# A change to a kernel

A Trainium2 kernel in raw Bass. Each change is traced through the code before it is run; then its result is given, and at the end why.

## The inputs

From the reference program:

~~~python
D_MODEL = 1024
BATCH = 1
SEQ = 128
DEPTH = 2
DEC_BATCH = 1
DEC_SEQ = 256
PAST_LEN = 128
GRID_W = 64
N_EVEN = (DEPTH + 1) // 2
N_ODD = DEPTH // 2
NORM_EPS = 1e-6
ROPE_THETA = 10000.0
Q_BLOCK = 128
A_HEADS = 8
A_KV_HEADS = 2
A_DIM = 64
A_GROUP = A_HEADS // A_KV_HEADS
B_HEADS = 8
B_DIM = 64
B_WIDTH = B_HEADS * B_DIM
DECAY_LORA = 64
ICLR_LORA = 64
GATE_LORA = 128
B_COLS = 3 * B_WIDTH + DECAY_LORA + ICLR_LORA + GATE_LORA
LNX_EPS = 64e-5
C_HEADS = 4
C_DIM = 128
C_WIDTH = C_HEADS * C_DIM
CONV_W = 3
CHUNK = 64
D_HEADS = 4
D_DIM = 64
D_VDIM = 128
D_QK = D_HEADS * 2 * D_DIM
D_V = D_HEADS * D_VDIM
EVEN_COLS = A_HEADS * A_DIM + 2 * A_KV_HEADS * A_DIM + B_COLS
EVEN_OUT = A_HEADS * A_DIM + B_WIDTH
ODD_COLS = 4 * C_WIDTH + 4 * C_HEADS + 2 * D_QK + D_V
ODD_OUT = C_WIDTH + D_V
N_EXPERTS = 64
TOP_K = 6
N_GROUPS = 8
TOPK_GROUPS = 4
EXPERT_FF = 256
SHARED_FF = 256
ROUTED_SCALE = 1.0
MOE_BLOCK = 128
kernel_name = 'hybrid_prefix_diffusion_step'
~~~

The reference program's inputs, by name, type and shape:

~~~text
x_prompt: float32 [1, 128, 1024]
x_sample: float32 [1, 256, 1024]
cache_attn_k: float32 [1, 1, 2, 128, 64]
cache_attn_v: float32 [1, 1, 2, 128, 64]
state_rwkv: float32 [1, 1, 2, 8, 64, 64]
state_delta: float32 [1, 1, 2, 4, 128, 128]
cache_diff_k: float32 [1, 1, 4, 2, 128, 64]
cache_diff_v: float32 [1, 1, 4, 128, 128]
c: float32 [1, 1024]
c_ctx: float32 [1024]
mod_w: float32 [2, 1024, 6144]
mod_b: float32 [2, 6144]
norm1_g: float32 [2, 1024]
norm2_g: float32 [2, 1024]
ev_w_in: float32 [1, 1024, 2560]
ev_w_out: float32 [1, 1024, 1024]
a_qn: float32 [1, 64]
a_kn: float32 [1, 64]
b_mu: float32 [1, 1792]
b_w0: float32 [1, 2, 512]
b_w2: float32 [1, 2, 64, 512]
b_a0: float32 [1, 2, 512]
b_a2: float32 [1, 2, 64, 512]
b_g2: float32 [1, 128, 512]
b_kk: float32 [1, 512]
b_ka: float32 [1, 512]
b_rk: float32 [1, 8, 64]
b_lnx_w: float32 [1, 512]
b_lnx_b: float32 [1, 512]
od_w_in: float32 [1, 1024, 3600]
od_w_out: float32 [1, 1024, 1024]
c_conv: float32 [1, 3, 1536]
c_A_log: float32 [1, 2, 4]
c_dt_bias: float32 [1, 2, 4]
c_onorm: float32 [1, 128]
d_qn: float32 [1, 64]
d_kn: float32 [1, 64]
d_lambda: float32 [1, 4, 64]
d_subln: float32 [1, 128]
router_w: float32 [2, 1024, 64]
router_bias: float32 [2, 64]
exp_w_gate: float32 [2, 64, 1024, 256]
exp_w_up: float32 [2, 64, 1024, 256]
exp_w_down: float32 [2, 64, 256, 1024]
sh_w_gate: float32 [2, 1024, 256]
sh_w_up: float32 [2, 1024, 256]
sh_w_down: float32 [2, 256, 1024]
~~~

## The kernel

This version passes the check below. Parts that the changes do not touch are left out, as marked.

~~~python
import math
from contextlib import ExitStack
import numpy as np
import concourse.bass as bass
from concourse import mybir
F32 = mybir.dt.float32
BF16 = mybir.dt.bfloat16
I32 = mybir.dt.int32
ALU = mybir.AluOpType
ACT = mybir.ActivationFunctionType
AX = mybir.AxisListType
P = 128
D = 1024
J = D // P
TILES = 3
NTOK = TILES * P
LAYERS = 2
EXPERTS = 64
FF = 256
GROUPS = 8
TOP_GROUPS = 4
TOP_K = 6
HEAD = 64
EVEN_COLS = 2560
ODD_COLS = 3600
EVEN_BLOCKS = [(0, 512), (512, 768), (768, 1280), (1280, 1792), (1792, 2304), (2304, 2560)]
ODD_BLOCKS = [(0, 512), (512, 1024), (1024, 1536), (1536, 2048), (2048, 2064), (2064, 2576), (2576, 3088),
              (3088, 3600)]
XB = 768
XR, XK, XV, XW, XG = 768, 1280, 1792, 2304, 2432
CQ, CK, CV, CZ, CAB, DQ, DV = 0, 512, 1024, 1536, 2048, 2064, 3088
DECAY = math.exp(-0.5)
LAM_INIT = 0.8 - 0.6 * math.exp(-0.3 * 1)
SLOTS = 128
NOWHERE = 4096
RING = 6
SLOT = 2048
LEVELS = 7
CONSTS = ["ident", "ones", "strict0", "incl0", "strict1", "incl1", "cum_incl0", "cum_excl0", "cum_incl1",
          "cum_excl1", "prev", "next", "both", "from_prev", "from_next", "slot_index"] + [f"join{k}" for k in range(LEVELS)]
NCOL = 80
# ... lines 42 to 84 left out
    def add(srcs):
        g = group[-1] + 1 if group else 0
        for s in srcs:
            pieces.append(s)
            group.append(g)
# ... lines 90 to 108 left out
def build(nc, w, outs):
    with ExitStack() as ctx:
        def sb(name, shape):
            return ctx.enter_context(nc.sbuf_tensor(name, shape, F32))
        sems = {}
        def sem(*name):
            n = "_".join(str(x) for x in name)
            if n not in sems:
                sems[n] = ctx.enter_context(nc.semaphore(n))
            return sems[n]
# ... lines 119 to 133 left out
        bank = [ctx.enter_context(nc.psum_tensor(f"bank{i}", [P, 512], F32)) for i in range(8)]
        wt_dram = nc.dram_tensor("routing_rows", [LAYERS, EXPERTS, NTOK], F32).ap()
        C = {n: consts[:, i * P:(i + 1) * P] for i, n in enumerate(CONSTS)}
# ... lines 137 to 143 left out
        def region(*sizes, at=0):
            got = []
            for n in sizes:
                got.append((at, n))
                at += n
            assert at <= 21200, at
            return [arena[:, a:a + n] for a, n in got]
        def hregion(a, n):
            return hT[:, :, :].rearrange("p j n -> p (j n)")[:, a:a + n]
        def heads(ap, n):
            return ap.rearrange("p (h d) -> p h d", h=n)
        def along(ap, n):
            return ap.unsqueeze(len(ap.shape)).broadcast_to(list(ap.shape) + [n])
        pieces, group, loops = weight_pieces(w)
        def slot(n):
            return ring[:, n % RING, :]
        def piece_value(n):
            return 16 * (n // RING + 1)
# ... lines 162 to 169 left out
        MEMBERS = ("pe", "act", "dve")
        def phase_end(me, eng, n):
            eng.drain().then_inc(sem("phase_done", me), 1)
            for other in MEMBERS:
                if other != me:
                    eng.wait_ge(sem("phase_done", other), n)
        def proj_of(l):
            cols = EVEN_COLS if l % 2 == 0 else ODD_COLS
            return arena[:, 0:TILES * cols].rearrange("p (t n) -> p t n", t=TILES), TILES * cols
        def projected(l, t, a, b, src):
            dst, src = proj_of(l)[0][:, t, a:b], src[:, 0:b - a]
            if l % 2 == 0 and a == 0:
                return (dst.rearrange("p (j k d) -> p k j d", j=4, k=2), src.rearrange("p (k j d) -> p k j d", j=4, k=2))
            return dst, src
        squares = arena[:, 0:J * NTOK].rearrange("p (j n) -> p j n", j=J)
        def wait_slot_free(sp, n):
            m = n - RING
            for l in range(LAYERS):
                if loops[l] <= m < loops[l] + 3 * EXPERTS:
                    e, k = divmod(m - loops[l], 3)
                    sp.wait_ge(sem("down_used" if k == 2 else "gate_up_used"), EXPERTS * l + e + 1)
                    return
            if m >= 0:
                sp.wait_ge(sem("ring_released"), group[m] + 1)
        def load_experts(sp, l):
            n0 = loops[l]
            def load(k, e):
                src = w[("exp_w_gate", "exp_w_up", "exp_w_down")[k % 3]]
                c = 2 if k % 3 == 2 else J
                sp.dma_start(slot(n0 + k).rearrange("p (c k) -> p c k", c=c),
                             src[l, bass.ds(e, 1)].rearrange("e (p c) n -> (e p) c n", c=c))\
                    .then_inc(sem("ring_loaded", (n0 + k) % RING), 16)
# ... lines 202 to 225 left out
        RWKV_UNITS = [(0, 0), (0, 1), (1, 0), (2, 1), (2, 0), (1, 1)]
        DELTA_STEPS = [[(0, 0), (0, 1)], [(1, 0), (2, 1)], [(2, 0), (1, 1)]]
        RWKV_KEEPS = (0, 1, 2, 3)
        DELTA_KEEPS = (0, 1)
# ... lines 230 to 251 left out
            def qk(self, t):
                return self.proj[:, t, self.base:self.base + 64 * self.nh]
            def unit(self, u):
                t, h = divmod(u, 8)
                kt = 1 if t == 0 else 3
                if self.even:
                    return t, kt, h % 4, 64 * (h // 4), 0, h // 4
                return t, kt, h // 2, 64 * (h % 2), h // 2, h // 2
            def values(self, t, kt, vh):
                if t > 0 and kt == 0:
                    return self.vc[:, vh, :]
                src = 0 if t == 0 else kt
                return self.proj[:, src, self.vbase + vh * self.vd:self.vbase + (vh + 1) * self.vd]
        attention = [Attention(l) for l in range(LAYERS)]
        class Inverse:
            def __init__(self, nt, off, t, tt, m1):
                four = lambda aps: [a.rearrange("p (h n) -> p h n", h=4) if len(a.shape) == 2 else a for a in aps]
                self.nt, self.off, self.t, self.tt, self.m1 = nt, four(off), four(t), four(tt), four(m1)
            def sem(self, name, g):
                return sem("inverse", name, g)
# ... lines 272 to 333 left out
        g_idx = g_idx.bitcast(I32)
        g_overflow = g_flag.bitcast(I32)[0:1, 0:1]
        y_load = [arena[:, a:a + 6144].rearrange("p (k n) -> p k n", k=TOP_K) for a in (0, g_at)]
        x_rows = [nc.dram_tensor(f"token_rows_{l}", [NTOK, D], F32).ap() for l in range(LAYERS)]
        y_rows = [nc.dram_tensor(f"choice_rows_{l}", [TOP_K * NTOK, D], F32).ap() for l in range(LAYERS)]
        class Turn:
            def __init__(self, l, e, i=None):
                self.l, self.e, self.i, self.b = l, e, i, e % 2
                n = loops[l] + 3 * e
                self.gate, self.up, self.down = n, n + 1, n + 2
            def count(self, back=0):
                n = EXPERTS * self.l + self.e + 1 - back
                return n if self.i is None else self.i * 2 + n
            def dmas(self, before=0):
                n = 16 * ((EXPERTS * self.l + self.e) // 2 + 1 - before)
                return n if self.i is None else self.i * 16 + n
            def column(self):
                return slice(self.e, self.e + 1) if self.i is None else bass.ds(self.i * 2 + self.e, 1)
            def loaded(self, eng, n):
                v = piece_value(n)
                eng.wait_ge(sem("ring_loaded", n % RING), v if self.i is None else self.i * 16 + v)
        def each_expert(eng, l, step):
            for e in (0, 1):
                step(Turn(l, e))
            with eng.Fori(0, EXPERTS // 2 - 2) as i:
                for e in (2, 3):
                    step(Turn(l, e, i))
            for e in (EXPERTS - 2, EXPERTS - 1):
                step(Turn(l, e))
        def after(turn):
            return Turn(turn.l, turn.e + 1, turn.i)
        def before(turn):
            return Turn(turn.l, turn.e - 1, turn.i)
        def choices(l, t):
            return 16 * ((2, 1)[t % 2] * l + t // 2 + 1)
        row_banks = (4, 5, 6, 7, 0, 1)
        N = EXPERTS
        DENSE_PE = [(("gu_ready",), 2 * N), (("down_done",), 2 * N)]
        SPARSE_PE = [(("xt_ready",), N), (("ht_ready",), N)]
        DENSE_ACT = [(("gate_silu",), 2 * N)]
        SPARSE_ACT = [(("xt_saved_a",), N), (("ht_saved",), N), (("slots_saved_a",), N), (("slot_silu",), N)]
        DENSE_DVE = [(("gu_saved",), 2 * N), (("hid_ready",), 2 * N)]
        SPARSE_DVE = [(("xt_saved_b",), N), (("slot_hidden",), N), (("slots_saved_b",), N), (("choices_summed",), TILES)]
        DENSE_POOL = [(("rows_loaded", b), 8 * N) for b in range(2)]
        SPARSE_POOL = [((n, b), 8 * N) for n in ("gathered", "scattered") for b in range(2)] +\
                      [(("choices_loaded", 0), 32), (("choices_loaded", 1), 16)]
        def by_load(eng, l, dense, sparse, dense_counts, sparse_counts):
            overflow = eng.value_load(g_overflow, min_val=0, max_val=1)
            with eng.If(overflow > 0):
                dense(l)
                for name, n in sparse_counts:
                    eng.sem_inc(sem(*name), n)
            with eng.Else():
                sparse(l)
                for name, n in dense_counts:
                    eng.sem_inc(sem(*name), n)
        @block.tensor
        def _(pe):
            phase = [0]
            used = [0]
            def mm(out, lhsT, rhs, start=True, stop=True, **kw):
                return nc.tensor.matmul(out, lhsT, rhs, start=start, stop=stop, **kw)
            def end_phase():
                phase[0] += 1
                phase_end("pe", pe, phase[0])
            def loaded(n):
                pe.wait_ge(sem("ring_loaded", n % RING), piece_value(n))
            def rows(n, per, width):
                return slot(n)[:, 0:per * width].rearrange("p (c k) -> p c k", c=per)
# ... lines 403 to 415 left out
            def norm(n):
                pe.wait_ge(sem("squares_ready"), n)
                for c in range(J):
                    last = mm(bank[1][:, 0:NTOK], C["ones"], squares[:, c, :], c == 0, c == J - 1)
                last.then_inc(sem("sumsq_ready"), 1)
# ... lines 421 to 466 left out
            def attend(l):
                A = attention[l]
# ... lines 469 to 478 left out
                def scores(u):
                    t, kt, qc, p0, kc, _ = A.unit(u)
                    if u == 0:
                        pe.wait_ge(sem("parts_loaded"), 64 * l + 32)
                        pe.wait_ge(sem("qT_saved"), TILES * l + TILES)
                        pe.wait_ge(sem("kT_saved"), TILES * l + TILES)
                    if u >= 2:
                        pe.wait_ge(sem("p_ready"), 24 * l + u - 1)
                    rhs = (A.kctx[p0:p0 + 64, kc, :] if kt == 1 else A.klat[p0:p0 + 64, kc, :, :])
                    mm(bank[u % 2][:, 0:kt * P], A.qt[p0:p0 + 64, t, qc, :], rhs).then_inc(sem("s_ready"), 1)
                def turn(u):
                    _, kt, *_ = A.unit(u)
                    pe.wait_ge(sem("p_ready"), 24 * l + u + 1)
                    if u >= 2:
                        pe.wait_ge(sem("pT_saved"), 24 * l + u - 1)
                    for k in range(kt):
                        last = nc.tensor.transpose(bank[2 + u % 2][:, k * P:(k + 1) * P],
                                                   A.p[:, u % 2, k * P:(k + 1) * P], C["ident"])
                    last.then_inc(sem("pT_ready"), 1)
                def weigh(u):
                    t, kt, _, _, _, vh = A.unit(u)
                    g, r = divmod(u, A.per_bank)
                    pe.wait_ge(sem("pT_saved"), 24 * l + u + 1)
                    if r == 0 and g >= 2:
                        pe.wait_ge(sem("o_saved"), 3 * l + g - 1)
                    for k in range(kt):
                        last = mm(bank[4 + g % 2][:, r * A.vd:(r + 1) * A.vd], A.pt[:, u % 2, k * P:(k + 1) * P],
                                  A.values(t, k, vh), k == 0, k == kt - 1)
                    last.then_inc(sem("o_ready"), 1)
# ... lines 508 to 692 left out
            def router(l):
# ... lines 694 to 710 left out
                for t in range(TILES):
                    for s in range(t):
                        mm(bank[2][:, 64 * t:64 * t + 64], C["ones"], m_t0[:, s, :], s == 0, False)
                    mm(bank[2][:, 64 * t:64 * t + 64], C["strict0"], m_t0[:, t, :], t == 0, True)
                for t in range(TILES):
# ... lines 716 to 731 left out
            def gate_up(gate, up, half):
                for w_, b in ((gate, 6), (up, 7)):
                    for c in range(J):
                        last = mm(bank[b][:, 0:NTOK], w_[:, c, half::2], hT[:, c, :], c == 0, c == J - 1)
                return last
            def down(wd, half, hid, opens):
                for t in range(TILES):
                    for b in range(2):
                        last = mm(bank[2 * t + b][:, :], hid[:, t * P:(t + 1) * P], wd[:, half, b * 512:(b + 1) * 512],
                                  opens, True, skip_group_check=True)
                return last
            def dense(l):
                q0 = 2 * (EXPERTS + 1) * l + 2
                n0 = loops[l]
                with pe.Fori(0, EXPERTS // 2) as i:
                    for e in range(2):
# ... lines 748 to 758 left out
                        pe.wait_ge(sem("hid_ready"), i * 4 + (q + 1))
                        down(dn, 0, x_h[0], False).then_inc(sem("down_done"), 1)
                        pe.wait_ge(sem("hid_ready"), i * 4 + (q + 2))
                        down(dn, 1, x_h[1], False).then_inc(sem("down_done"), 1)
                        pe.drain().then_inc(sem("down_used"), 1)
                pe.drain().then_inc(sem("y_sums_ready"), 1)
            def sparse(l):
                pe.drain().then_inc(sem("y_sums_ready"), 1)
                pe.wait_ge(sem("y_sums_saved"), 6 * (l + 1))
                def turn_tokens(x):
                    pe.wait_ge(sem("gathered", x.b), x.dmas())
                    if x.l or x.e:
                        pe.wait_ge(sem("xt_saved_a"), x.count(1))
                        pe.wait_ge(sem("xt_saved_b"), x.count(1))
                    for c in range(J):
                        last = nc.tensor.transpose(bank[c // 4][:, (c % 4) * P:(c % 4 + 1) * P],
                                                   g_x[x.b][:, c * P:(c + 1) * P], C["ident"])
                    last.then_inc(sem("xt_ready"), 1)
                def hidden(x):
                    pe.wait_ge(sem("xt_saved_a"), x.count())
                    pe.wait_ge(sem("xt_saved_b"), x.count())
                    x.loaded(pe, x.gate)
                    x.loaded(pe, x.up)
                    if x.count(2) is not None and (x.l or x.e >= 2):
                        pe.wait_ge(sem("slot_hidden"), x.count(2))
                    for o, n in ((0, x.gate), (FF, x.up)):
                        for c in range(J):
                            last = mm(bank[2 + x.b][:, o:o + FF], g_xt[x.b][:, c, :], rows(n, J, FF)[:, c, :], c == 0,
                                      c == J - 1)
                    last.then_inc(sem("gate_up_used"), 1)
                def turn_hidden(x):
                    pe.wait_ge(sem("slot_hidden"), x.count())
                    if x.l or x.e:
                        pe.wait_ge(sem("ht_saved"), x.count(1))
                    for c in range(2):
                        last = nc.tensor.transpose(bank[4][:, c * P:(c + 1) * P], g_h[x.b][:, c::2], C["ident"])
                    last.then_inc(sem("ht_ready"), 1)
                def output(x):
                    pe.wait_ge(sem("ht_saved"), x.count())
                    x.loaded(pe, x.down)
                    if x.l or x.e:
                        pe.wait_ge(sem("slots_saved_a"), x.count(1))
                        pe.wait_ge(sem("slots_saved_b"), x.count(1))
                    for half in range(2):
                        for c in range(2):
                            last = mm(bank[5 + half][:, :], g_ht[x.b][:, c, :],
                                      rows(x.down, 2, D)[:, c, 512 * half:512 * (half + 1)], c == 0, c == 1)
                    last.then_inc(sem("down_used"), 1)
                def step(x):
                    hidden(x)
                    if x.e + 1 < EXPERTS:
                        turn_tokens(after(x))
                    turn_hidden(x)
                    if x.e:
                        output(before(x))
                turn_tokens(Turn(l, 0))
                each_expert(pe, l, step)
                output(Turn(l, EXPERTS - 1))
            def experts(l):
                q0 = 2 * (EXPERTS + 1) * l
                n = first[l]["shared"]
                gate, up, dn = (rows(n, J, FF), rows(n + 1, J, FF), rows(n + 2, 2, D))
                loaded(n)
                loaded(n + 1)
                gate_up(gate, up, 0).then_inc(sem("gu_ready"), 1)
                pe.wait_ge(sem("gu_saved"), q0 + 1)
                gate_up(gate, up, 1).then_inc(sem("gu_ready"), 1)
                pe.drain().then_inc(sem("ring_released"), 1)
                loaded(n + 2)
                pe.wait_ge(sem("hid_ready"), q0 + 1)
                down(dn, 0, x_h[0], True).then_inc(sem("down_done"), 1)
                pe.wait_ge(sem("hid_ready"), q0 + 2)
                down(dn, 1, x_h[1], False).then_inc(sem("down_done"), 1)
                pe.drain().then_inc(sem("ring_released"), 1)
                by_load(pe, l, dense, sparse, DENSE_PE, SPARSE_PE)
                pe.wait_ge(sem("y_sums_saved"), 6 * (l + 1))
                pe.wait_ge(sem("y_total_ready"), l + 1)
                for k in range(6):
                    t, half = divmod(k, 2)
                    for i in range(4):
                        last = nc.tensor.transpose(bank[k][:, i * P:(i + 1) * P], x_y[:, t, 4 * half + i::J], C["ident"])
                    last.then_inc(sem("yT_ready"), 1)
                end_phase()
# ... lines 842 to 854 left out
        def _(act):
            phase = [0]
            chain = [0]
            def link(ins):
                chain[0] += 1
                ins.then_inc(sem("act_chain"), 1)
                act.wait_ge(sem("act_chain"), chain[0])
            def f(out, in_, func, **kw):
                return nc.scalar.activation(out, in_, func, **kw)
            def rsqrt(ap, scale, eps):
                link(f(ap, ap, ACT.Ln, scale=scale, bias=eps))
                return f(ap, ap, ACT.Exp, scale=-0.5)
            def end_phase():
                phase[0] += 1
                phase_end("act", act, phase[0])
            def load(out, in_, s):
                act.dma_start(out, in_).then_inc(s, 16)
            def rows_of(ap, n=P):
                return ap.unsqueeze(0).broadcast_to([n] + list(ap.shape))
# ... lines 874 to 891 left out
            def norm(n):
                if n == 1:
                    act.wait_ge(sem("x_loaded"), 16)
                else:
                    act.wait_ge(sem("x_ready"), n - 1)
                f(squares, xT[:, :, :], ACT.Square).then_inc(sem("squares_ready"), 1)
                act.wait_ge(sem("sumsq_ready"), n)
                link(f(rstd[:, :], bank[1][:, 0:NTOK], ACT.Ln, scale=1.0 / D, bias=eps6))
                f(rstd[:, :], rstd[:, :], ACT.Exp, scale=-0.5).then_inc(sem("rstd_ready"), 1)
            def projection(l):
                proj, _ = proj_of(l)
                k = 0
                for a, b in (EVEN_BLOCKS if l % 2 == 0 else ODD_BLOCKS):
                    for t in range(TILES):
                        if k % 2 == 1:
                            act.wait_ge(sem("proj_ready"), 18 * l + k + 1)
                            nc.scalar.copy(*projected(l, t, a, b, bank[k % 6])).then_inc(sem("proj_saved", 1), 1)
                        k += 1
                end_phase()
            def load_cached(l):
                A = attention[l]
# ... lines 913 to 925 left out
            def conv_silu():
                for t in range(TILES):
                    act.wait_ge(sem("conv_done"), t + 1)
                    f(conv_exp(t), proj1[:, t, 0:1536], ACT.Exp, scale=-1.0).then_inc(sem("conv_exp_ready"), 1)
            def attend(l):
                A = attention[l]
# ... lines 932 to 967 left out
            def invert(inv, n, groups=(0, 1)):
                for k in range(1, LEVELS):
                    for g in groups:
                        act.wait_ge(inv.sem("m_ready", g), 6 * n + k)
                        nc.scalar.copy(inv.m1[g], bank[g][:, :].rearrange("p (h n) -> p h n", h=4))\
                            .then_inc(inv.sem("m_saved", g), 1)
# ... lines 974 to 1042 left out
            def output_projection(l):
                act.wait_ge(sem("mixed_ready"), l + 1)
                for k in (0, 2, 4):
                    t, half = divmod(k, 2)
                    act.wait_ge(sem("mixedT_ready"), 6 * l + k + 1)
                    nc.scalar.copy(hT[:, 4 * half:4 * half + 4, t * P:(t + 1) * P], heads(bank[k][:, :], 4))\
                        .then_inc(sem("mixedT_saved", 0), 1)
                end_phase()
            def router(l):
                for k in (0, 2, 4):
                    act.wait_ge(sem("rows_ready"), 6 * l + k + 1)
                    nc.scalar.copy(x_y[:, k // 2, 0:512], bank[row_banks[k]][:, :]).then_inc(sem("rows_saved_a"), 1)
                act.wait_ge(sem("rows_saved_a"), 3 * (l + 1))
                act.wait_ge(sem("rows_saved_b"), 3 * (l + 1))
                load(x_rows[l].rearrange("(t p) d -> p t d", t=TILES), x_y, sem("rows_stored"))
                act.wait_ge(sem("logits_ready"), l + 1)
                f(m_sc, heads(bank[2][:, 0:192], 3), ACT.Exp, scale=-1.0).then_inc(sem("logit_exps"), 1)
                act.wait_ge(sem("routingT_saved"), l + 1)
                load(wt_dram[l], m_wt[0:EXPERTS, :], sem("routing_stored"))
                end_phase()
            def silu(half, q, l, i=None):
                v = lambda n: n if i is None else i * 4 + n
                act.wait_ge(sem("gu_ready"), v(q + 1))
                if i is not None or l:
                    act.wait_ge(sem("gu_saved"), v(q - 1))
                f(x_e[half], bank[6][:, 0:NTOK], ACT.Silu).then_inc(sem("gate_silu"), 1)
            def save_sums(l):
                act.wait_ge(sem("y_sums_ready"), l + 1)
                for k in (0, 2, 4):
                    nc.scalar.copy(x_y[:, k // 2, 0:512], bank[k][:, :]).then_inc(sem("y_sums_saved"), 1)
            def dense(l):
                q0 = 2 * (EXPERTS + 1) * l + 2
                with act.Fori(0, EXPERTS // 2) as i:
                    for e in range(2):
                        for half in range(2):
                            silu(half, q0 + 2 * e + half, l, i)
                save_sums(l)
            def sparse(l):
                save_sums(l)
                def tokens(x):
                    act.wait_ge(sem("xt_ready"), x.count())
                    if x.l or x.e >= 2:
                        act.wait_ge(sem("gate_up_used"), x.count(2))
                    nc.scalar.copy(g_xt[x.b][:, 0:4, :], heads(bank[0][:, :], 4)).then_inc(sem("xt_saved_a"), 1)
                def step(x):
                    act.wait_ge(sem("gate_up_used"), x.count())
                    if x.l or x.e >= 2:
                        act.wait_ge(sem("slot_hidden"), x.count(2))
                    f(g_s[x.b], bank[2 + x.b][:, 0:FF], ACT.Silu).then_inc(sem("slot_silu"), 1)
                    if x.e + 1 < EXPERTS:
                        tokens(after(x))
                    act.wait_ge(sem("ht_ready"), x.count())
                    if x.l or x.e >= 2:
                        act.wait_ge(sem("down_used"), x.count(2))
                    nc.scalar.copy(g_ht[x.b], heads(bank[4][:, 0:2 * P], 2)).then_inc(sem("ht_saved"), 1)
                    if x.e:
                        save(before(x))
                def save(x):
                    act.wait_ge(sem("down_used"), x.count())
                    if x.l or x.e >= 2:
                        act.wait_ge(sem("scattered", x.b), x.dmas(1))
                    nc.scalar.copy(g_y[x.b][:, 0:512], bank[5][:, :]).then_inc(sem("slots_saved_a"), 1)
                tokens(Turn(l, 0))
                each_expert(act, l, step)
                save(Turn(l, EXPERTS - 1))
            def experts(l):
                nc.scalar.preload_act_table(ACT.Silu)
                act.wait_ge(sem("rows_stored"), 16 * (l + 1))
                q0 = 2 * (EXPERTS + 1) * l
                silu(0, q0, l)
                silu(1, q0 + 1, l)
                by_load(act, l, dense, sparse, DENSE_ACT, SPARSE_ACT)
                nc.scalar.preload_act_table_set("natural_log_exp_and_others")
                end_phase()
# ... lines 1117 to 1142 left out
        def _(dve):
            phase = [0]
            chain = [0]
            def link(ins):
                chain[0] += 1
                ins.then_inc(sem("dve_chain"), 1)
                dve.wait_ge(sem("dve_chain"), chain[0])
            def tt(out, a, b, op):
                return nc.vector.tensor_tensor(out, a, b, op)
            def ts(out, a, s1, op0, s2=None, op1=None):
                if op1 is None:
                    return nc.vector.tensor_scalar(out, a, s1, None, op0)
                return nc.vector.tensor_scalar(out, a, s1, s2, op0, op1)
            def stt(out, a, s, b, op0, op1):
                return nc.vector.scalar_tensor_tensor(out=out, in0=a, scalar=s, in1=b, op0=op0, op1=op1)
            def total(out, a, op=ALU.add, **kw):
                return nc.vector.tensor_reduce(out, a, AX.X, op, **kw)
            def copy(out, a):
                return nc.vector.tensor_copy(out, a)
            def recip(ap):
                return nc.vector.reciprocal(ap, ap)
            def sigmoid_of(ap):
                link(ts(ap, ap, 1.0, ALU.add))
                return recip(ap)
            def end_phase():
                phase[0] += 1
                phase_end("dve", dve, phase[0])
            def modulation(l):
                if l == 0:
                    dve.wait_ge(sem("cond_exps"), 1)
                    link(sigmoid_of(cond_exp[:, :, :]))
                    tt(cond[:, :, :], cond[:, :, :], cond_exp[:, :, :], ALU.mult).then_inc(sem("cond_ready"), 1)
                end_phase()
                link(tt(mods[:, :, :, :].rearrange("p s j c -> p (s j) c"),
                        bank[0][:, 0:96].rearrange("p (k c) -> p k c", c=2),
                        along(mod_b[:, l, :, :].rearrange("p s j -> p (s j)"), 2), ALU.add))
                for which, s in ((0, 1), (1, 4)):
                    link(stt(mods[:, s, :, :], mods[:, s, :, :], 1.0, along(gains[:, l, which, :], 2), ALU.add, ALU.mult))
            def norm(n):
                l, which = divmod(n - 1, 2)
                if n == 1:
                    dve.wait_ge(sem("x_loaded"), 16)
                dve.wait_ge(sem("rstd_ready"), n)
                link(tt(squares, xT[:, :, :], rstd[:, :].unsqueeze(1).broadcast_to([P, J, NTOK]), ALU.mult))
                for j in range(J):
                    for c, a, b in ((0, 0, P), (1, P, NTOK)):
                        last = ts(hT[:, j, a:b], squares[:, j, a:b], mods[:, 3 * which + 1, j, c:c + 1], ALU.mult,
                                  mods[:, 3 * which, j, c:c + 1], ALU.add)
                last.then_inc(sem("h_ready"), 1)
            def projection(l):
                proj, _ = proj_of(l)
                k = 0
                for a, b in (EVEN_BLOCKS if l % 2 == 0 else ODD_BLOCKS):
                    for t in range(TILES):
                        if k % 2 == 0:
                            dve.wait_ge(sem("proj_ready"), 18 * l + k + 1)
                            copy(*projected(l, t, a, b, bank[k % 6])).then_inc(sem("proj_saved", 0), 1)
                        k += 1
                end_phase()
                dve.wait_ge(sem("params_loaded"), 128 * l + 16 * 8)
            def token_shift():
                tmp = attention[0].t1[:, 0:448]
                for b in range(4):
                    dve.wait_ge(sem("near_ready"), b + 1)
                    for t in range(TILES):
                        x = proj0[:, t, XB + 448 * b:XB + 448 * (b + 1)]
                        link(stt(tmp, bank[3 * (b % 2) + t][:, 0:448], 0.5, x, ALU.mult, ALU.subtract))
                        link(tt(tmp, tmp, r_mu[:, 448 * b:448 * (b + 1)], ALU.mult))
                        link(tt(x, x, tmp, ALU.add))
                    dve.drain().then_inc(sem("near_saved"), 1)
# ... lines 1213 to 1232 left out
            def attend(l):
                A = attention[l]
# ... lines 1235 to 1327 left out
            def rwkv():
# ... lines 1329 to 1333 left out
                link(recip(th))
                ts(th, th, -2.0, ALU.mult, 1.0, ALU.add).then_inc(sem("lora_ready"), 1)
                wide = lambda ap: ap.unsqueeze(1).broadcast_to([P, TILES, 512])
                kk = proj0[:, :, 0:512]
# ... lines 1338 to 1420 left out
            def delta():
# ... lines 1422 to 1439 left out
                link(tt(d_g, d_g, td(params[:, 6144:6152]), ALU.mult))
                ts(d_g, d_g, -1.0, ALU.mult).then_inc(sem("g_ready"), 1)
                link(sigmoid_of(d_beta))
                link(ts(d_neg, d_beta, -1.0, ALU.mult))
# ... lines 1444 to 1534 left out
            def router(l):
# ... lines 1536 to 1552 left out
                above, equal = (a.rearrange("p (t i j) -> p t i j", t=TILES, i=GROUPS) for a in m_rank)
                tt(above, gj, gi, ALU.is_gt)
                link(tt(equal, gj, gi, ALU.is_equal))
                link(tt(equal, equal, lower_index.unsqueeze(1).broadcast_to([P, TILES, GROUPS, GROUPS]), ALU.mult))
                link(tt(above, above, equal, ALU.add))
                link(total(heads(sel, TILES), above))
                link(ts(sel, sel, float(TOP_GROUPS), ALU.is_lt))
                link(ts(pen, sel, 1.0, ALU.subtract, 1e30, ALU.mult))
                mk = m_mk.rearrange("p t e -> p (t e)").rearrange("p (k e) -> p k e", e=8)
                link(tt(mk, bi, along(sel, 8), ALU.mult))
# ... lines 1563 to 1567 left out
                def scan(t):
                    return nc.vector.tensor_tensor_scan(m_cum[:, t, :], C["ones"][:, 0:EXPERTS], m_eq[:, t, :], 0.0,
                                                        ALU.mult, ALU.add)
                for t in range(TILES):
                    ts(m_t0[:, t, :], m_mk[:, t, :], best[:, t, TOP_K - 1:TOP_K], ALU.is_gt)
                    last = ts(m_eq[:, t, :], m_mk[:, t, :], best[:, t, TOP_K - 1:TOP_K], ALU.is_equal)
                link(last)
                for t in range(TILES):
                    scan(t)
                room = m_small[:, 96:99]
                link(total(room, m_t0))
                link(ts(room, room, -1.0, ALU.mult, float(TOP_K), ALU.add))
                for t in range(TILES):
                    last = ts(m_cum[:, t, :], m_cum[:, t, :], room[:, t:t + 1], ALU.is_le)
                link(last)
                link(tt(m_eq, m_eq, m_cum, ALU.mult))
# ... lines 1584 to 1586 left out
                link(total(norm_, m_w))
                link(ts(norm_, norm_, 1e-20, ALU.add))
                link(recip(norm_))
                tt(m_w, m_w, along(norm_, EXPERTS), ALU.mult).then_inc(sem("routing_ready"), 1)
# ... lines 1591 to 1596 left out
                chosen_from = m_sc
                link(ts(chosen_from, m_cum, 1.0, ALU.subtract, float(NTOK), ALU.mult))
                copy(g_tab[:, :, :, 0], token_col.unsqueeze(1).broadcast_to([P, TILES, EXPERTS]))
                copy(g_tab[:, :, :, 1], along(tile_cols, EXPERTS))
                copy(g_tab[:, :, :, 2], chosen_from)
                link(copy(g_tab[:, :, :, 3], m_w))
                link(tt(m_w, m_w, g_tab[:, :, :, 3], ALU.subtract))
                link(copy(g_tab[:, :, :, 4], m_w))
                link(tt(m_w, m_w, g_tab[:, :, :, 4], ALU.subtract))
                link(copy(g_tab[:, :, :, 5], m_w))
                dve.wait_ge(sem("places_ready"), l + 1)
                link(stt(g_pos, heads(bank[2][:, 0:192], TILES), 1.0, m_t0, ALU.add, ALU.mult))
                link(ts(g_pos, g_pos, 1.0, ALU.subtract))
                most = m_small[:, 102:103]
                link(total(most, bank[2][:, 192:256], ALU.max))
                link(ts(g_overflow, most[0:1, :], float(SLOTS), ALU.is_gt))
                dve.drain().then_inc(sem("table_ready"), 1)
                groups = EXPERTS // 4
                dve.wait_ge(sem("table_ready"), l + 1)
                dve.sem_inc(sem("one_hot_used"), 2)
                with dve.Fori(0, groups // 2) as i:
                    for b in range(2):
                        dve.wait_ge(sem("one_hot_used"), i * 2 + ((groups + 2) * l + b + 1))
                        for q in range(4):
                            for t in range(TILES):
                                last = ts(g_one[b][:, q, t, :], C["slot_index"],
                                          g_pos[:, t, bass.ds(i * 8 + (4 * b + q), 1)], ALU.is_equal)
                        last.then_inc(sem("one_hot_ready"), 1)
# ... lines 1625 to 1628 left out
                link(tt(src, src, picks[:, 1, :], ALU.add))
                link(ts(src, src, float(NOWHERE), ALU.add))
                copy(g_rows[:, 0, :], src)
                link(tt(dst, src, picks[:, 2, :], ALU.add))
# ... lines 1633 to 1640 left out
            def hidden_half(half, q, l, i=None, e=0):
                v = lambda n: n if i is None else i * 4 + n
                dve.wait_ge(sem("gate_silu"), v(q + 1))
                if i is not None or l:
                    dve.wait_ge(sem("down_done"), v(q - 1))
                tt(x_h[half], bank[7][:, 0:NTOK], x_e[half], ALU.mult).then_inc(sem("gu_saved"), 1)
                dve.wait_ge(sem("gu_saved"), v(q + 1))
                if i is None:
                    dve.drain().then_inc(sem("hid_ready"), 1)
                    return
                if half == 0:
                    dve.wait_ge(sem("rows_loaded", e), i * 16 + 16 * (l * EXPERTS // 2 + 1))
                tt(x_h[half], x_h[half], x_bc[e], ALU.mult).then_inc(sem("hid_ready"), 1)
            def save_sums(l):
                dve.wait_ge(sem("y_sums_ready"), l + 1)
                for k in (1, 3, 5):
                    copy(x_y[:, k // 2, 512:1024], bank[k][:, :]).then_inc(sem("y_sums_saved"), 1)
            def dense(l):
                q0 = 2 * (EXPERTS + 1) * l + 2
                with dve.Fori(0, EXPERTS // 2) as i:
                    for e in range(2):
                        for half in range(2):
                            hidden_half(half, q0 + 2 * e + half, l, i, e)
                save_sums(l)
                dve.wait_ge(sem("y_sums_saved"), 6 * (l + 1))
            def sparse(l):
                save_sums(l)
                def tokens(x):
                    dve.wait_ge(sem("xt_ready"), x.count())
                    if x.l or x.e >= 2:
                        dve.wait_ge(sem("gate_up_used"), x.count(2))
                    copy(g_xt[x.b][:, 4:8, :], heads(bank[1][:, :], 4)).then_inc(sem("xt_saved_b"), 1)
                def save(x):
                    dve.wait_ge(sem("down_used"), x.count())
                    if x.l or x.e >= 2:
                        dve.wait_ge(sem("scattered", x.b), x.dmas(1))
                    copy(g_y[x.b][:, 512:1024], bank[6][:, :]).then_inc(sem("slots_saved_b"), 1)
                def step(x):
                    dve.wait_ge(sem("slot_silu"), x.count())
                    if x.l or x.e >= 2:
                        dve.wait_ge(sem("ht_ready"), x.count(2))
                    stt(g_h[x.b], bank[2 + x.b][:, FF:2 * FF], g_w[:, x.column()], g_s[x.b], ALU.mult, ALU.mult)\
                        .then_inc(sem("slot_hidden"), 1)
                    if x.e + 1 < EXPERTS:
                        tokens(after(x))
                    if x.e:
                        save(before(x))
                tokens(Turn(l, 0))
                each_expert(dve, l, step)
                save(Turn(l, EXPERTS - 1))
                dve.wait_ge(sem("y_sums_saved"), 6 * (l + 1))
                for t in range(TILES):
                    dve.wait_ge(sem("choices_loaded", t % 2), choices(l, t))
                    for k in range(TOP_K):
                        link(tt(x_y[:, t, :], x_y[:, t, :], y_load[t % 2][:, k, :], ALU.add))
                    dve.drain().then_inc(sem("choices_summed"), 1)
            def experts(l):
                q0 = 2 * (EXPERTS + 1) * l
                hidden_half(0, q0, l)
                hidden_half(1, q0 + 1, l)
                by_load(dve, l, dense, sparse, DENSE_DVE, SPARSE_DVE)
                dve.drain().then_inc(sem("y_total_ready"), 1)
                for k in range(6):
                    t, half = divmod(k, 2)
                    c = min(t, 1)
                    dve.wait_ge(sem("yT_ready"), 6 * l + k + 1)
                    for i in range(4):
                        j = 4 * half + i
                        x = xT[:, j, t * P:(t + 1) * P]
                        last = stt(x, bank[k][:, i * P:(i + 1) * P], mods[:, 5, j, c:c + 1], x, ALU.mult, ALU.add)
                last.then_inc(sem("x_ready"), 1)
                dve.wait_ge(sem("x_ready"), 2 * l + 2)
                end_phase()
# ... lines 1714 to 1726 left out
        def _(pool):
            def masked_parts(inv, n, groups=(0, 1)):
                for k in range(LEVELS):
                    mask = C[f"join{k}"].unsqueeze(1).broadcast_to([P, 4, P])
                    for g in groups:
                        if k == 0:
                            pool.wait_ge(inv.sem("nt_ready", g), n + 1)
                            if n:
                                pool.wait_ge(inv.sem("m_ready", g), 6 * n)
                        elif k == 1:
                            pool.wait_ge(inv.sem("t_ready", g), 7 * n + 1)
                        else:
                            pool.wait_ge(inv.sem("m_ready", g), 6 * n + k - 1)
                        nc.gpsimd.tensor_tensor(inv.off[g], inv.nt[g], mask, ALU.mult)\
                            .then_inc(inv.sem("off_ready", g), 1)
            def dense(l):
                q0 = 2 * (EXPERTS + 1) * l
                with pool.Fori(0, EXPERTS // 2) as i:
                    for e in range(2):
                        pool.wait_ge(sem("hid_ready"), i * 4 + max(q0 + 2 * e, 1))
                        pool.dma_start(x_bc[e], wt_dram[l, bass.ds(i * 2 + e, 1), :].broadcast_to([P, NTOK]))\
                            .then_inc(sem("rows_loaded", e), 16)
            def sparse(l):
                def index(x, k):
                    c = g_idx[:, 2 * k + x.b:2 * k + x.b + 1]
                    nc.gpsimd.tensor_copy(c, g_rows[:, k, x.column()])
                    pool.drain()
                    return bass.IndirectOffsetOnAxis(ap=c, axis=0)
                def gather(x):
                    if x.l or x.e >= 2:
                        pool.wait_ge(sem("gathered", x.b), x.dmas(1))
                        pool.wait_ge(sem("xt_ready"), x.count(2))
                    i = index(x, 0)
                    nc.gpsimd.indirect_dma_start(g_x[x.b], None, x_rows[l], i, bounds_check=NTOK - 1,
                                                 oob_is_err=False).then_inc(sem("gathered", x.b), 16)
                def scatter(x):
                    if x.l or x.e >= 2:
                        pool.wait_ge(sem("scattered", x.b), x.dmas(1))
                    pool.wait_ge(sem("slots_saved_a"), x.count())
                    pool.wait_ge(sem("slots_saved_b"), x.count())
                    i = index(x, 1)
                    nc.gpsimd.indirect_dma_start(y_rows[l], i, g_y[x.b], None, bounds_check=TOP_K * NTOK - 1,
                                                 oob_is_err=False).then_inc(sem("scattered", x.b), 16)
                def step(x):
                    if x.e + 2 < EXPERTS:
                        gather(Turn(x.l, x.e + 2, x.i))
                    scatter(x)
                gather(Turn(l, 0))
                gather(Turn(l, 1))
                each_expert(pool, l, step)
                for b in range(2):
                    pool.wait_ge(sem("scattered", b), 8 * EXPERTS * (l + 1))
                for t in range(TILES):
                    if t >= 2:
                        pool.wait_ge(sem("choices_summed"), TILES * l + t - 1)
                    pool.dma_start(y_load[t % 2], y_rows[l].rearrange("(k t p) d -> t p k d", k=TOP_K, t=TILES)[t])\
                        .then_inc(sem("choices_loaded", t % 2), 16)
            def experts(l):
                pool.wait_ge(sem("routing_stored"), 16 * (l + 1))
                pool.wait_ge(sem("rows_stored"), 16 * (l + 1))
                pool.wait_ge(sem("phase_done", "dve"), 8 * l + 7)
                by_load(pool, l, dense, sparse, DENSE_POOL, SPARSE_POOL)
            for u in range(len(RWKV_UNITS)):
                masked_parts(r_inverse, u)
            experts(0)
            for n in range(len(DELTA_STEPS)):
                masked_parts(d_inverse, len(RWKV_UNITS) + n)
            experts(1)
_PLAIN = ["mod_w", "ev_w_in", "ev_w_out", "a_qn", "a_kn", "b_mu", "b_w0", "b_w2", "b_a0", "b_a2", "b_g2", "b_kk", "b_ka",
          "b_rk", "b_lnx_w", "b_lnx_b", "od_w_in", "od_w_out", "c_conv", "c_A_log", "c_dt_bias", "c_onorm", "d_qn",
          "d_kn", "d_lambda", "d_subln", "router_w", "router_bias", "exp_w_gate", "exp_w_up", "exp_w_down",
          "sh_w_gate", "sh_w_up", "sh_w_down"]
_OUTS = {"yT": (P, J, NTOK), "k_a": (P, 128), "v_a": (P, 128), "state_r": (P, 2, 4, 64), "state_d": (P, 2, 4, 128),
         "k_d": (P, 512), "v_d": (P, 512)}
def kernel(**inputs):
# ... lines 1802 to 1818 left out
    lay["rope"] = rope_rows().reshape(2, P, 2, HEAD).transpose(1, 0, 2, 3)
    nc = _bacc.Bacc("TRN2", target_bir_lowering=False, num_devices=1)
    arrays, aps = {}, {}
    for n, a in lay.items():
        a = _np.ascontiguousarray(a)
        arrays[f"in_{n}"] = a
        aps[n] = nc.dram_tensor(f"in_{n}", a.shape, _mybir.dt.from_np(a.dtype), kind="ExternalInput").ap()
    outs = {n: nc.dram_tensor(f"out_{n}", s, _mybir.dt.float32, kind="ExternalOutput").ap() for n, s in _OUTS.items()}
# ... lines 1827 to 1829 left out
    y = got["yT"].reshape(D, NTOK).T
    return (y[None, :P], y[None, P:],
            got["k_a"].reshape(P, 2, 64).transpose(1, 0, 2)[None, None],
            got["v_a"].reshape(P, 2, 64).transpose(1, 0, 2)[None, None],
            got["state_r"].reshape(2, 64, 2, 4, 64).transpose(2, 3, 0, 4, 1).reshape(1, 1, 2, 8, 64, 64),
            got["state_d"].transpose(1, 2, 0, 3)[None, None],
            got["k_d"].reshape(P, 4, 2, 64).transpose(1, 2, 0, 3)[None, None],
            got["v_d"].reshape(P, 4, P).transpose(1, 0, 2)[None, None])
~~~

## The check

Each version is built for the chip and then run in the instruction-level simulator with its race detector on. The run must end, and the outputs must be finite and agree with the reference within bounds. A version can fail by a data race, a semaphore race, a deadlock, NaN or inf, wrong values, a read of memory that it has not written, or a refusal by the build. The simulator fills memory that was never written with NaN and refuses most reads of bytes that still belong to an earlier tile.

## Change 1, to the kernel above

~~~diff
--- before.py
+++ after.py
@@ -1609,7 +1609,7 @@
                 link(ts(g_pos, g_pos, 1.0, ALU.subtract))
                 most = m_small[:, 102:103]
                 link(total(most, bank[2][:, 192:256], ALU.max))
-                link(ts(g_overflow, most[0:1, :], float(SLOTS), ALU.is_gt))
+                link(ts(g_overflow, most[0:1, :], float(SLOTS if l else 0), ALU.is_gt))
                 dve.drain().then_inc(sem("table_ready"), 1)
                 groups = EXPERTS // 4
                 dve.wait_ge(sem("table_ready"), l + 1)
~~~

### Trace

1. The diff has one hunk, in DVE `router(l)`. The compare constant that produces `g_overflow` becomes 0 for l = 0 and stays 128 for l = 1. Same operands and same engine; only `g_overflow`, an I32 view of `g_flag`, can change value. No bank, semaphore or shape changes.

2. Value. `most` is the maximum of `bank[2][:, 192:256]`, compared earlier with SLOTS, so it is the largest per-expert load. There are 384 tokens × 6 choices over 64 experts, 36 on average, so the maximum is above 0. `is_gt` then gives 1, inside `min_val=0, max_val=1`. With `overflow > 0`, layer 0 takes `dense` on PE, ACT, DVE and Pool alike. Layer 1 keeps the old threshold; for an input that passes sparsely it most likely stays sparse. The question becomes whether dense in layer 0 followed by sparse in layer 1 holds.

3. Can engines disagree about the branch? The flag is written through `link(...)` and a drain before DVE ends its phase. PE and ACT cross `phase_end`, and Pool waits `phase_done dve >= 7`. All four read the same 1.

4. Dense counts, layer 0, `q0 = 2`. The shared expert leaves gate_silu, gu_saved, hid_ready and down_done at 2. Trip i=0, e=0, half 0 has q=2: gate_silu ≥ 3, down_done ≥ 1, gu_saved ≥ 3, rows_loaded[0] ≥ 16. The printed PE line waits hid_ready ≥ q+1. Middle trip i=16, e=1, half 1: q=5, gate_silu ≥ 70, down_done ≥ 68, which is the end of the previous use of `x_h[1]` (index 67). Last trip i=31, same place: gate_silu ≥ 130, down_done ≥ 128; 130 increments exist in total. The counts close.

5. Pool dense. i=0: hid_ready ≥ 1, then ≥ 2. i=1: ≥ 4, then ≥ 6. Four means both halves of expert 0 have read `x_bc[0]`, so its overwrite is safe. DVE waits `rows_loaded[e]` at 16(i+1), and the next load of that buffer follows hid_ready, so two loads never share that semaphore in flight. The final value is 512. The Trainium skill's DMA page makes the full 16 the only proof of landing, and each wait asks for the full multiple.

6. PSUM. Shared `down(dn, 0, ..., True)` opens banks 0 to 5; every later one uses `opens=False`. The PSUM page says a start clears written bits over the bank and later matmuls add where they are set. Each output covers its full bank, and gate_up uses only banks 6 and 7, so the routed sums add onto the shared sum. ACT waits gu_ready before reading bank 6, and DVE reads bank 7 after gate_silu. The PE lines guarding reuse of 6 and 7 are left out (748 to 758), so that guard and `gate_up_used` are not traced.

7. Ending of dense. PE drains into y_sums_ready = 1. ACT copies banks 0, 2, 4 and DVE copies 1, 3, 5, reaching y_sums_saved = 6. DVE waits 6, then raises y_total_ready; PE waits both before reusing the banks. Could `x_y` be overwritten while `x_rows[0]` is stored from it? ACT waits rows_stored ≥ 16 before its first silu, and all later sums depend on that.

8. Compensation for skipped sparse work. PE adds 64 to xt_ready and ht_ready; ACT adds 64 to four semaphores; DVE 64 to three and choices_summed 3; Pool 512 to each gathered and scattered, choices_loaded 32 and 16. A sparse layer makes 32 DMAs × 16 = 512 per buffer, and tiles 0, 2 / 1 give 32 / 16: equal.

9. Layer 1 entry. Turn(1,0): `dmas()` = 528 = 512 + 16, `count(1)` = 64, `count(2)` = 63, scattered `dmas(1)` = 512. The last turn, e=63, needs gathered[1] ≥ 1024. choices_loaded for t=0 needs 48 and t=2 needs 64; `choices_summed` for t=2 needs 3+2−1 = 4. All are reachable, and no early DMA can meet 528 because Pool issues it after its own sem_inc.

10. Does layer 1 read gather buffers that layer 0's sparse pass used to fill? Out-of-bounds rows are skipped in `g_x`, so leftovers get transposed. The same read occurred in layer 0 of the passing code with no earlier sparse pass, so those bytes had writers by then. Contents stay inside their own slot, and such slots are not scattered. `y_rows[1]` and `x_rows[1]` are separate per layer, so nothing from layer 0 is missed there.

11. Weights. `wt_dram[0]` is stored from `m_wt` and awaited through routing_stored. Layout of `x_bc`, `x_h`, `x_e` against `g_flag` is left out and cannot be checked.

12. Weighing: the riskiest new access is Pool's load into `x_bc[e]`, closed by `hid_ready` and `rows_loaded`. No printed line yields a fault; doubt remains in the unseen dense lines and buffer layout. A pass is expected, with the exact dense fallback giving the same sums.

Verdict before the run: it passes the check (chance of passing: 83 in 100).

### Result

The version deadlocked.

~~~text
DeadlockException: Deadlock detected!
simulate(): machine quiescent with 19 timeline(s) still parked — deadlock:
  core 0 I-11149: parked on SemWait { wait: SyncWait { sync_type: semaphore, id: 249, ant_name: Some("inverse_nt_ready_0"), wait_mode: sem_ge_imm, wait_value: Some(7), wait_reg: None }, receive_overhead_ns: 8 }
  core 0 I-235: parked on SemWait { wait: SyncWait { sync_type: semaphore, id: 107, ant_name: Some("ring_released"), wait_mode: sem_ge_imm, wait_value: Some(22), wait_reg: None }, receive_overhead_ns: 0 }
  core 0 I-4318: parked on SemWait { wait: SyncWait { sync_type: semaphore, id: 118, ant_name: Some("h_ready"), wait_mode: sem_ge_imm, wait_value: Some(3), wait_reg: None }, receive_overhead_ns: 12 }
  core 0 I-7345: parked on SemWait { wait: SyncWait { sync_type: semaphore, id: 119, ant_name: Some("proj_ready"), wait_mode: sem_ge_imm, wait_value: Some(20), wait_reg: None }, receive_overhead_ns: 8 }
[cut]
~~~

## Trying a fix

Pool has left `experts(0)` and waits for `inverse_nt_ready_0` 7; ACT waits for `proj_ready` 20 (18 + 1 + 1); `h_ready` 3, likely PE's wait, is missing because DVE never finishes `norm(3)`. DVE's own line must be in the cut part. DVE `link` waits for `dve_chain` at the Python count `chain[0]`. Building `sparse(0)` calls it TILES × TOP_K = 18 times, but the changed threshold makes layer 0 run `dense`, which has no link. `SPARSE_DVE` does not add these 18, so the first later link, in `modulation(1)`, waits for a value 18 too high. The skipped branch must supply 18. `by_load` already pays such counts, so the list is the place, and it covers both layers. ACT's, PE's and Pool's printed sparse branches call no link.

~~~diff
--- before.py
+++ after.py
@@ -374,5 +374,6 @@
         SPARSE_ACT = [(("xt_saved_a",), N), (("ht_saved",), N), (("slots_saved_a",), N), (("slot_silu",), N)]
         DENSE_DVE = [(("gu_saved",), 2 * N), (("hid_ready",), 2 * N)]
-        SPARSE_DVE = [(("xt_saved_b",), N), (("slot_hidden",), N), (("slots_saved_b",), N), (("choices_summed",), TILES)]
+        SPARSE_DVE = [(("xt_saved_b",), N), (("slot_hidden",), N), (("slots_saved_b",), N), (("choices_summed",), TILES),
+                      (("dve_chain",), TILES * TOP_K)]
         DENSE_POOL = [(("rows_loaded", b), 8 * N) for b in range(2)]
         SPARSE_POOL = [((n, b), 8 * N) for n in ("gathered", "scattered") for b in range(2)] +\
~~~

After `dense(0)` DVE adds 18 to `dve_chain`, so the link in `modulation(1)` finds its count. All earlier links were waited for, and the addition precedes the later ones in program order, so no wait passes early. If layer 1 runs sparse, its own 18 links count normally. The risk left is a second fault that the deadlock hid, in layer 1's sparse pass after a dense one, such as gather buffers holding bytes never written or non-finite leftovers. Chance of passing: 87 in 100.

The patched version stopped with an error in the simulator.

~~~text
RuntimeError: Attempt to update semaphore #190 gathered_0 in software dma but it must start at 0 and instead its value is 512
~~~

### A second try, on top of the first

The deadlock is gone; the first cause held, and an error it hid shows. Layer 0 ran dense, so Pool's `by_load` raised `gathered_0` by 8 × 64 = 512 with `sem_inc`. Layer 1's first gather is the first software DMA on it, and it must find 0. `scattered` and `choices_loaded` have the same slip, and so has `rows_loaded` when sparse precedes dense. The repair must keep `sem_inc` off Pool's DMA semaphores: each layer gets its own, counted from 0. To keep eight in all, dense row loads use the `gathered` pair, since the branches exclude each other, and choice loads follow on `scattered`: Pool has waited for 512 there, so tile t needs 512 + 16(t // 2 + 1).

~~~diff
--- before.py
+++ after.py
@@ -346,5 +346,5 @@
                 return n if self.i is None else self.i * 2 + n
             def dmas(self, before=0):
-                n = 16 * ((EXPERTS * self.l + self.e) // 2 + 1 - before)
+                n = 16 * (self.e // 2 + 1 - before)
                 return n if self.i is None else self.i * 16 + n
             def column(self):
@@ -366,5 +366,5 @@
             return Turn(turn.l, turn.e - 1, turn.i)
         def choices(l, t):
-            return 16 * ((2, 1)[t % 2] * l + t // 2 + 1)
+            return 8 * EXPERTS + 16 * (t // 2 + 1)
         row_banks = (4, 5, 6, 7, 0, 1)
         N = EXPERTS
@@ -376,7 +376,6 @@
         SPARSE_DVE = [(("xt_saved_b",), N), (("slot_hidden",), N), (("slots_saved_b",), N), (("choices_summed",), TILES),
                       (("dve_chain",), TILES * TOP_K)]
-        DENSE_POOL = [(("rows_loaded", b), 8 * N) for b in range(2)]
-        SPARSE_POOL = [((n, b), 8 * N) for n in ("gathered", "scattered") for b in range(2)] +\
-                      [(("choices_loaded", 0), 32), (("choices_loaded", 1), 16)]
+        DENSE_POOL = []
+        SPARSE_POOL = []
         def by_load(eng, l, dense, sparse, dense_counts, sparse_counts):
             overflow = eng.value_load(g_overflow, min_val=0, max_val=1)
@@ -768,5 +767,5 @@
                 pe.wait_ge(sem("y_sums_saved"), 6 * (l + 1))
                 def turn_tokens(x):
-                    pe.wait_ge(sem("gathered", x.b), x.dmas())
+                    pe.wait_ge(sem("gathered", x.l, x.b), x.dmas())
                     if x.l or x.e:
                         pe.wait_ge(sem("xt_saved_a"), x.count(1))
@@ -1101,6 +1100,6 @@
                 def save(x):
                     act.wait_ge(sem("down_used"), x.count())
-                    if x.l or x.e >= 2:
-                        act.wait_ge(sem("scattered", x.b), x.dmas(1))
+                    if x.e >= 2:
+                        act.wait_ge(sem("scattered", x.l, x.b), x.dmas(1))
                     nc.scalar.copy(g_y[x.b][:, 0:512], bank[5][:, :]).then_inc(sem("slots_saved_a"), 1)
                 tokens(Turn(l, 0))
@@ -1651,5 +1650,5 @@
                     return
                 if half == 0:
-                    dve.wait_ge(sem("rows_loaded", e), i * 16 + 16 * (l * EXPERTS // 2 + 1))
+                    dve.wait_ge(sem("gathered", l, e), i * 16 + 16)
                 tt(x_h[half], x_h[half], x_bc[e], ALU.mult).then_inc(sem("hid_ready"), 1)
             def save_sums(l):
@@ -1674,6 +1673,6 @@
                 def save(x):
                     dve.wait_ge(sem("down_used"), x.count())
-                    if x.l or x.e >= 2:
-                        dve.wait_ge(sem("scattered", x.b), x.dmas(1))
+                    if x.e >= 2:
+                        dve.wait_ge(sem("scattered", x.l, x.b), x.dmas(1))
                     copy(g_y[x.b][:, 512:1024], bank[6][:, :]).then_inc(sem("slots_saved_b"), 1)
                 def step(x):
@@ -1692,5 +1691,5 @@
                 dve.wait_ge(sem("y_sums_saved"), 6 * (l + 1))
                 for t in range(TILES):
-                    dve.wait_ge(sem("choices_loaded", t % 2), choices(l, t))
+                    dve.wait_ge(sem("scattered", l, t % 2), choices(l, t))
                     for k in range(TOP_K):
                         link(tt(x_y[:, t, :], x_y[:, t, :], y_load[t % 2][:, k, :], ALU.add))
@@ -1747,5 +1746,5 @@
                         pool.wait_ge(sem("hid_ready"), i * 4 + max(q0 + 2 * e, 1))
                         pool.dma_start(x_bc[e], wt_dram[l, bass.ds(i * 2 + e, 1), :].broadcast_to([P, NTOK]))\
-                            .then_inc(sem("rows_loaded", e), 16)
+                            .then_inc(sem("gathered", l, e), 16)
             def sparse(l):
                 def index(x, k):
@@ -1755,18 +1754,19 @@
                     return bass.IndirectOffsetOnAxis(ap=c, axis=0)
                 def gather(x):
+                    if x.e >= 2:
+                        pool.wait_ge(sem("gathered", x.l, x.b), x.dmas(1))
                     if x.l or x.e >= 2:
-                        pool.wait_ge(sem("gathered", x.b), x.dmas(1))
                         pool.wait_ge(sem("xt_ready"), x.count(2))
                     i = index(x, 0)
                     nc.gpsimd.indirect_dma_start(g_x[x.b], None, x_rows[l], i, bounds_check=NTOK - 1,
-                                                 oob_is_err=False).then_inc(sem("gathered", x.b), 16)
+                                                 oob_is_err=False).then_inc(sem("gathered", x.l, x.b), 16)
                 def scatter(x):
-                    if x.l or x.e >= 2:
-                        pool.wait_ge(sem("scattered", x.b), x.dmas(1))
+                    if x.e >= 2:
+                        pool.wait_ge(sem("scattered", x.l, x.b), x.dmas(1))
                     pool.wait_ge(sem("slots_saved_a"), x.count())
                     pool.wait_ge(sem("slots_saved_b"), x.count())
                     i = index(x, 1)
                     nc.gpsimd.indirect_dma_start(y_rows[l], i, g_y[x.b], None, bounds_check=TOP_K * NTOK - 1,
-                                                 oob_is_err=False).then_inc(sem("scattered", x.b), 16)
+                                                 oob_is_err=False).then_inc(sem("scattered", x.l, x.b), 16)
                 def step(x):
                     if x.e + 2 < EXPERTS:
@@ -1777,10 +1777,10 @@
                 each_expert(pool, l, step)
                 for b in range(2):
-                    pool.wait_ge(sem("scattered", b), 8 * EXPERTS * (l + 1))
+                    pool.wait_ge(sem("scattered", l, b), 8 * EXPERTS)
                 for t in range(TILES):
                     if t >= 2:
                         pool.wait_ge(sem("choices_summed"), TILES * l + t - 1)
                     pool.dma_start(y_load[t % 2], y_rows[l].rearrange("(k t p) d -> t p k d", k=TOP_K, t=TILES)[t])\
-                        .then_inc(sem("choices_loaded", t % 2), 16)
+                        .then_inc(sem("scattered", l, t % 2), 16)
             def experts(l):
                 pool.wait_ge(sem("routing_stored"), 16 * (l + 1))
~~~

Every Pool DMA semaphore now starts its layer at 0 and rises only through DMAs. The eight names replace eight, so no further semaphore is needed. Waits dropped at a layer's first two experts concerned the previous layer, which phase ends already order. Choice loads come after Pool's wait for 512, so ACT's and DVE's waits for at most 496 stay safe. Left are a use of an old name in an unprinted line, and non-finite leftovers in the gather buffers of layer 1. Chance of passing: 80 in 100.

The patched version passed the check.

The run, not made on a chip, confirms that the two repairs suffice together, with layer 0 still forced dense. The two patches together cure both faults and give up no part of the change. No run tested the `rows_loaded` and `choices_loaded` hunks alone, where the second try's claim of the same slip rests on the rule. That the first later link is in `modulation(1)` rests on an unprinted call order.

## Why change 1 failed

DVE `link` adds to `chain[0]` while the program is built, and both arms of `by_load` are built though one executes. While layer 0 ran sparse, its links executed and `dve_chain` kept pace.

The second rule is the Trainium skill's, on its DMA page: a semaphore used by a DMA must be 0 at its first DMA use. `by_load` breaks it by standing in for skipped DMAs with `sem_inc`. For `gathered`, a sparse layer 0 protected the kernel: the first gather came before any addition, and the later count was made by DMAs alone.

A chip would wait for ever on the missing links too, by the code's arithmetic (not run).

The trace in hindsight. Step 8 went wrong. It checked the skipped arm's compensation, "DVE 64 to three and choices_summed 3", only for semaphores already in `SPARSE_DVE`, and took the list as complete. Both `chain[0] += 1` and the `link(tt(x_y[:, t, :], ...` loop in DVE `sparse` are printed, so the miss could be found before the run.

Steps 8 and 9 also had the second fault in hand. Step 8 counted Pool's 512 on `gathered`, and step 9 relied on Pool issuing the gather after "its own sem_inc". Both asked whether the numbers close, and neither asked whether a DMA semaphore may be raised by hand before its first DMA. The first try's patch kept that compensation as well.

Step 9 entered layer 1 on expert counters alone and never visited `modulation(1)`. Its "All are reachable" is false in the first run, because DVE stops before the experts of layer 1.

Step 5 has a wrong number. At i=1, e=0, Pool waits for 4 + max(0, 1) = 5, not 4. That is harmless: `x_bc[1]` was requested at `hid_ready` 2, so 5 is reachable.

Step 10 closed its question on the passing code having made the same read, which is weak support. The patched version passed with that question open, so it cost nothing here.

Step 12 repeats the miss. "No printed line yields a fault" is false, and its doubt went to the unseen dense lines and the buffer layout instead.

To carry over. When a change sends execution down the other arm of a run-time branch, list every semaphore the skipped arm increments, including those hidden in helpers with a build-time counter such as `link`, and check each against what the other arm itself adds, the compensation list and the first wait after the branch. For each entry in that list, check also whether a software DMA (Pool's) uses the semaphore for the first time only afterwards, since it must then still be 0.
